# A change to a kernel

A Trainium2 kernel in Tile. Each change is traced through the code before it is run; then its result is given, and at the end why.

## The inputs

From the reference program:

~~~python
D_MODEL = 1024
BATCH = 1
SEQ = 256
DEPTH = 2
MIX_WIDTH = D_MODEL
SGU_CHUNK = 128
SGU_WIDTH = MIX_WIDTH // 2
SGU_GROUPS = 4
SGU_GROUP_DIM = SGU_WIDTH // SGU_GROUPS
ATT_WIDTH = MIX_WIDTH - SGU_WIDTH
ATT_HEAD_DIM = 64
ATT_HEADS = ATT_WIDTH // ATT_HEAD_DIM
IDX_HEADS = 4
IDX_HEAD_DIM = 64
TOPK_MAX = 256
ROPE_THETA = 500000.0
ROPE_FRACTION = 4
D_FF = 2816
Q_BLOCK = 128
RMS_EPS = 1e-6
N_MOD = 9
OFF_SGU_U = 0
OFF_SGU_V = OFF_SGU_U + SGU_WIDTH
OFF_Q = OFF_SGU_V + SGU_WIDTH
OFF_K = OFF_Q + ATT_WIDTH
OFF_V = OFF_K + ATT_WIDTH
OFF_IQ = OFF_V + ATT_WIDTH
OFF_IK = OFF_IQ + IDX_HEADS * IDX_HEAD_DIM
OFF_IW = OFF_IK + IDX_HEAD_DIM
PROJ_WIDTH = OFF_IW + IDX_HEADS
GRID_W = 64
CTX_LEN = 256
N_MIXERS = 2
N_ATTN_LAYERS = (DEPTH + N_MIXERS - 1) // N_MIXERS
N_LRU_LAYERS = DEPTH // N_MIXERS
HEAD_DIM = 64
N_HEADS = D_MODEL // HEAD_DIM
N_KV_HEADS = 4
GQA_GROUP = N_HEADS // N_KV_HEADS
WINDOW = 128
BLOCK = 128
ROPE_BASE = 10000.0
D_RNN = 1280
CONV_W = 4
def setup_inputs(seed=0):
    out = dict(first_inputs(seed))
    for name, value in second_inputs(seed + 1).items():
        if name != "x":
            out[name + "_2"] = value
    return out
def setup_inputs(seed=0):
    import zlib
    import numpy as np
    out = dict(_drawn_inputs(seed))
    spreads = {}
    factors = {'ada_b': 3.473,
     'norm_ffn1': 8.0,
     'norm_mix': 5.043,
     'sgu_b': 8.0,
     'norm_ffn2': 8.0,
     'final_norm': 8.068,
     'attn_sink_2': 64.0,
     'lru_conv_b_2': 18.49,
     'lru_b_a_2': 200.0,
     'lru_b_i_2': 200.0,
     'ada_b_2': 6.196,
     'norm_g_2': 3.566,
     'lru_w_a_2': 6.678,
     'lru_w_i_2': 3.135}
    for name, (base, spread) in spreads.items():
        noise = np.random.default_rng([zlib.crc32(name.encode()), seed]).standard_normal(out[name].shape)
        drawn = base * np.exp(spread * noise) if base else spread * noise
        out[name] = __import__('jax').numpy.asarray(drawn.astype(out[name].dtype))
    for name, factor in factors.items():
        out[name] = (out[name] * factor).astype(out[name].dtype)
    return out
~~~

## The kernel

This version passes the check below. Parts that the changes do not touch are left out, as marked.

~~~python
from contextlib import ExitStack
import numpy as np
import concourse.bass as bass
import concourse.tile as tile
from concourse import mybir
from concourse._compat import with_exitstack
F = mybir.dt.float32
FR = mybir.dt.float32r
I32 = mybir.dt.int32
AF = mybir.ActivationFunctionType
OP = mybir.AluOpType
AX = mybir.AxisListType
D = 1024
S = 256
# ... lines 15 to 52 left out
        self.fn, self.chunks, self.pe, self.needs, self.gives, self.glue = fn, chunks, pe, needs, gives, glue
class Chunk:
    def __init__(self, parts, dims, use=None, pre=None, plain=False):
        self.parts, self.dims, self.use, self.pre, self.plain = parts, dims, use, pre, plain
# ... lines 57 to 66 left out
class Builder:
    LS, LT, RAW, HI = 4, 6, 5, 5
    CG = 2
# ... lines 70 to 87 left out
    def g(self, dt=F):
        return self.p_g.tile([128, 1024], dt, name=self.name("g"), tag="g")
    def h(self, dt=F):
        return self.p_h.tile([128, 512], dt, name=self.name("h"), tag="h")
    def sm(self):
        return self.p_sm.tile([128, 32], F, name=self.name("s"), tag="s")
    def ps(self):
        return self.p_ps.tile([128, 512], F, name=self.name("ps"), tag="ps")
    def st(self, out, fn, chunks=(), pe=0.0, needs=(), gives=(), glue=False):
        out.append(Step(fn, list(chunks), pe, list(needs), list(gives), glue))
# ... lines 98 to 116 left out
        nc.scalar.copy(out=hi[:, :n], in_=ch.raw[:, :n])
# ... lines 118 to 200 left out
        self.nc.scalar.copy(out=hi, in_=src)
# ... lines 202 to 213 left out
    def setup(self):
# ... lines 215 to 218 left out
        for j, nm in enumerate(("c", "c_2", "c_ctx_2")):
            src = t[nm] if nm == "c_ctx_2" else t[nm][0]
            nc.scalar.dma_start(out=cc[8 * j:8 * j + 8, :128], in_=src.rearrange("(k p) -> k p", p=128))
        self.ident = cst[:, C_ID:C_ID + 128]
# ... lines 223 to 227 left out
        one = self.h()
# ... lines 229 to 246 left out
    def setup_vecs(self, i, parts):
        nc = self.nc
        rows = self.h()
# ... lines 250 to 259 left out
        nc.scalar.copy(out=self.vcol[i], in_=p[:, :n])
# ... lines 261 to 268 left out
        for tt in range(2):
            self.nc.sync.dma_start(out=self.xr[:, tt], in_=self.t["x"][0, tt * 128:(tt + 1) * 128, :])
    def setup_rope(self):
# ... lines 272 to 288 left out
        for out, quarter in ((self.rsin, 0.0), (self.rcos, 0.25)):
# ... lines 290 to 295 left out
            src = an[:, :16]
            for cpart in (c1, c2, c3):
                nc.vector.scalar_tensor_tensor(out=rr, in0=kk, scalar=-cpart, in1=src, op0=OP.mult, op1=OP.add)
                src = rr
# ... lines 300 to 304 left out
    def setup_ctx(self):
        nc, t = self.nc, self.t
        nc.gpsimd.dma_start(out=self.cr, in_=t["ctx_2"][0].rearrange("(t p) d -> p t d", p=128))
        self.sink = self.const(16, "sink")
        sk = t["attn_sink_2"]
        nc.gpsimd.dma_start(out=self.sink, in_=bass.AP(tensor=sk.tensor, offset=sk.offset, ap=[[0, 128], [1, 16]]))
    def setup_lru(self):
        nc, t = self.nc, self.t
        rows = self.h()
# ... lines 314 to 322 left out
        self.rows = rows
    def setup_lru2(self):
        nc, rows = self.nc, self.rows
        self.rows = None
# ... lines 327 to 354 left out
    def ada_sums(self, w, j, c0, st, bias=None):
# ... lines 356 to 382 left out
        nc, st = self.nc, {}
# ... lines 384 to 401 left out
        self.st(out, sums, pe=0.45, needs=[], gives=[((id(dst), 0), 1.5)])
        self.st(out, fin, pe=0.45, needs=[(id(dst), 0)], gives=[((id(dst), 1), 1.0)])
        return out
    def ada_row(self, w, b, j, c0, kind, dst, gain=None):
        nc, st = self.nc, {}
# ... lines 407 to 412 left out
        self.st(out, parts, gives=[((id(dst), 0), 3.0)])
# ... lines 414 to 427 left out
        self.st(out, fin, pe=0.9, needs=[(id(dst), 0)], gives=[((id(dst), 1), 1.5)])
        return out
    def ada_both(self, w, j, kind, b, g, dsts):
        nc, out, st = self.nc, [], {}
# ... lines 432 to 458 left out
        self.st(out, fin, pe=0.9, needs=[(id(dsts), 0)], gives=[((id(d), 1), 1.0) for d in dsts])
# ... lines 460 to 472 left out
        self.st(out, fn, pe=1.8, needs=[(id(src), 1)], gives=[((id(dst), 1), 1.5)])
# ... lines 474 to 485 left out
    def norm(self, x, A, SH, hT, e, vec_events=False):
        nc = self.nc
        chains, trs = [], []
        for tt in range(2):
# ... lines 490 to 496 left out
            def tr(tt=tt, st=st):
# ... lines 498 to 500 left out
                ts = slice(tt * 128, (tt + 1) * 128)
                for half in range(2):
                    p = self.blocks_T(h[:, half * 512:(half + 1) * 512], 4).rearrange("p (k t) -> p k t", k=4)
                    v = self.h().rearrange("p (k t) -> p k t", k=4)
                    for k in range(4):
                        a, b = [z[0][:, 4 * half + k:4 * half + k + 1] for z in (A, SH)]
                        if k < 2:
                            nc.vector.tensor_scalar(out=v[:, k], in0=p[:, k], scalar1=a, scalar2=b,
                                                    op0=OP.mult, op1=OP.add)
                        else:
                            nc.scalar.activation(out=v[:, k], in_=p[:, k], func=AF.Identity, scale=a, bias=b)
                    self.put_split(hT[half][:, :, ts], hT[2 + half][:, :, ts], v)
# ... lines 513 to 516 left out
    def in_pair(self, out, w, c0, hT, done, needs=(), gives=()):
        st = {}
        for h in range(2):
            ch = Chunk([(None, w[h * 512:(h + 1) * 512, c0:c0 + 256].rearrange("(k p) c -> p k c", p=128))], (4, 256))
            def fn(h=h, ch=ch):
                if h == 0:
                    st["p"] = self.ps().rearrange("p (m t) -> p m t", m=2)
                mm, p = self.nc.tensor.matmul, st["p"]
                xh, xl = hT[h], hT[2 + h]
                for m in range(2):
                    cs = slice(m * 128, (m + 1) * 128)
# ... lines 528 to 539 left out
    def tok_chunks(self, out, w, r0, nk, c0, n, src, done, needs=(), gives=()):
        st = {}
        for q in range(nk // 2):
            rows = slice(r0 + q * 256, r0 + (q + 1) * 256)
            ch = Chunk([(None, w[rows, c0:c0 + n].rearrange("(k p) c -> p k c", p=128))], (2, n))
            def fn(q=q, ch=ch):
                if q == 0:
                    st["p"] = [self.ps(), self.ps()]
                mm = self.nc.tensor.matmul
                for kk in range(2):
                    k = q * 2 + kk
                    xh, xl = src(k)
                    for tt in range(2):
                        ts = slice(tt * 128, (tt + 1) * 128)
# ... lines 554 to 561 left out
    def out_mm(self, acc, ch, ah, al, tt, first, last):
        mm = self.nc.tensor.matmul
        ts = slice(tt * 128, (tt + 1) * 128)
        for c in range(2):
            cs = slice(c * 512, (c + 1) * 512)
# ... lines 567 to 569 left out
        for c in range(2):
            cs = slice(c * 512, (c + 1) * 512)
            mm(acc[2 * tt + c], al[:, ts], ch.hi[:, cs], start=False, stop=last)
    def out_steps(self, w, order, act, e, finish, gives, tail=4):
        per, acc = [], []
        nk = len(order)
        chs = {k: Chunk([(None, w[k * 128:(k + 1) * 128, :])], (D,)) for k in order}
        def use(k, tts):
            if k == order[0] and 0 in tts:
                acc[:] = [self.ps() for _ in range(4)]
            for tt in tts:
                self.out_mm(acc, chs[k], act[k][0], act[k][1], tt, k == order[0], k == order[-1])
                if k == order[-1]:
# ... lines 583 to 585 left out
        for k in order[:nk - tail]:
            out = []
            self.st(out, lambda k=k: use(k, (0, 1)), [chs[k]], 2.65, needs=[(e, "a", k)])
            per.append(out)
        last = []
        for tt in range(2):
            for k in order[nk - tail:]:
                self.st(last, lambda tt=tt, k=k: use(k, (tt,)), [chs[k]] if tt == 0 else [], 1.32,
                        needs=[(e, "a", k)], gives=[gives(tt)] if k == order[-1] else (), glue=tt + k > order[nk - tail])
        return per, last
    def add_gated(self, x, y, tt, G):
        nc = self.nc
        for c in range(2):
            cs = slice(c * 512, (c + 1) * 512)
            u = self.h()
            nc.vector.tensor_tensor(out=u, in0=y[c], in1=G[0][:, cs], op=OP.mult)
            nc.vector.tensor_tensor(out=x[:, tt, cs], in0=x[:, tt, cs], in1=u, op=OP.add)
    def add_normed(self, x, y, tt, G):
# ... lines 604 to 608 left out
        nc.vector.tensor_tensor(out=ss[:, 2:3], in0=ss[:, 0:1], in1=ss[:, 1:2], op=OP.add)
        r = self.rstd(ss[:, 2:3])
        for c in range(2):
            cs = slice(c * 512, (c + 1) * 512)
            u = self.h()
            nc.vector.scalar_tensor_tensor(out=u, in0=y[c], scalar=r, in1=G[0][:, cs], op0=OP.mult, op1=OP.mult)
            nc.vector.tensor_tensor(out=x[:, tt, cs], in0=x[:, tt, cs], in1=u, op=OP.add)
# ... lines 616 to 618 left out
    def put_act(self, act, k, src):
        ah, al = self.act_tile()
        self.put_split(ah, al, src)
# ... lines 622 to 625 left out
        out, st = [], {}
# ... lines 627 to 636 left out
    def sqrelu_pair(self, w1, hT, act, e, i, needs):
        nc = self.nc
        out = []
        def got(p):
            r = self.h().rearrange("p (m t) -> p m t", m=2)
            nc.scalar.activation(out=r, in_=p, func=AF.Relu)
# ... lines 643 to 646 left out
    def mlp(self, pair, w_in, w_out, hT, e, finish, gives):
        n = w_out.shape[0] // 256
        act = [None] * (2 * n)
        per, last = self.out_steps(w_out, list(range(2 * n)), act, e, finish, gives)
        out = []
        for i in range(n):
# ... lines 653 to 655 left out
            if i >= 2:
                for k in (2 * i - 4, 2 * i - 3):
                    if k < 2 * n - 4:
                        out += per[k]
        return out + last
    def ctx_out(self, out, w, r0, nk, act, y, first, needs, gives):
        nc = self.nc
        def done(c):
            def fn(p):
                cs = slice(c * 512, (c + 1) * 512)
                if first and c == 0:
                    y[:] = [self.g(), self.g()]
                for tt in range(2):
                    if first:
                        nc.scalar.copy(out=y[tt][:, cs], in_=p[tt])
                    else:
                        nc.vector.tensor_tensor(out=y[tt][:, cs], in0=y[tt][:, cs], in1=p[tt], op=OP.add)
# ... lines 673 to 678 left out
    def ctx_mlp(self, w1, w2, hT, y, e):
        out = []
        n, per = DFF2 // 256, self.CG
        for g in range(n // per):
            act = [None] * (2 * per)
            for i in range(per):
                out += self.sqrelu_pair(w1[:, g * per * 256:(g + 1) * per * 256], hT, act, (e, g), i,
                                        [(e, "T", 0), (e, "T", 1)] if g + i == 0 else ())
            if g == n // per - 1:
                self.st(out, hT.clear)
            self.ctx_out(out, w2, g * per * 256, 2 * per, act, y, g == 0, [((e, g), "a", 2 * per - 1)], [((e, "y"), 1.5)])
        return out
    def rope16(self, t, n, tt):
# ... lines 692 to 703 left out
        tt_(out=x2, in0=d, in1=e, op=OP.add)
    def blocks_T(self, src, n):
        p = self.ps()
        for j in range(n):
            self.nc.tensor.transpose(p[:, j * 128:(j + 1) * 128], src[:, j * 128:(j + 1) * 128], self.ident)
        return p
    def mix(self, l, hT, e, finish, gives):
        nc, t = self.nc, self.t
        w = t["mix_w_in"][l]
        out, st = [], {}
        Q0, K0, V0, I0 = 1024, 1536, 2048, 2560
        tsl = [slice(0, 128), slice(128, 256)]
        def prep_sgu():
            raw = self.h().rearrange("p (g s) -> p g s", g=4)
            nc.gpsimd.dma_start(out=raw, in_=t["sgu_w"][l].rearrange("g t s -> t g s"))
            bs = self.h()
            b = t["sgu_b"][l]
            nc.gpsimd.dma_start(out=bs, in_=bass.AP(tensor=b.tensor, offset=b.offset, ap=[[0, 128], [1, 512]]))
            st["sw"], st["bs"] = raw, bs.rearrange("p (g s) -> p g s", g=4)
        def sgu_T():
            p = self.blocks_T(st["sw"].rearrange("p g s -> p (g s)"), 4)
# ... lines 725 to 742 stand in the diff
                i = self.h().rearrange("p (n k) -> p n k", k=64)
                nc.scalar.copy(out=i[:, :5], in_=p[tt][:, :320].rearrange("p (n k) -> p n k", k=64))
                wi = self.sm()
                nc.scalar.copy(out=wi[:, :4], in_=p[tt][:, 320:324])
                self.rope16(i, 5, tt)
                nc.vector.tensor_copy(out=i[:, 5], in_=i[:, 4])
                st["i"].append(i)
                st["wi"].append(wi)
        def got_qk(key):
            def got(p):
                st[key + "t"] = []
                for tt in range(2):
                    q = self.h().rearrange("p (n k) -> p n k", k=64)
                    nc.scalar.copy(out=q, in_=p[tt].rearrange("p (n k) -> p n k", k=64))
                    self.rope16(q, 8, tt)
                    st[key + "t"].append(q)
            return got
        def got_v(p):
            st["v"] = self.g().rearrange("p (t c) -> p t c", t=2)
            for tt in range(2):
                nc.scalar.copy(out=st["v"][:, tt], in_=p[tt])
        def got_va(p):
            st["va"] = self.g().rearrange("p (t c) -> p t c", t=2)
            for tt in range(2):
# ... lines 767 to 794 stand in the diff
            st[f"sc{tt}"] = sc
        def topk(tt):
            n = 128 * (tt + 1)
            sc = st[f"sc{tt}"]
            for r in range(8):
                m8 = self.sm()
                nc.vector.max(out=m8[:, :8], in_=sc[:, :n])
                nc.vector.match_replace(out=sc[:, :n], in_to_replace=m8[:, :8], in_values=sc[:, :n], imm_value=-BIG)
# ... lines 803 to 821 stand in the diff
            sc = st[f"sc{tt}"]
# ... lines 823 to 835 stand in the diff
            for i, pt in enumerate(P):
                nc.vector.tensor_reduce(out=mx[:, i * hp:(i + 1) * hp], in_=pt, axis=AX.X, op=OP.max)
            nc.vector.tensor_scalar(out=mx[:, 8:16], in0=mx[:, :8], scalar1=-1.0, scalar2=None, op0=OP.mult)
            for h in range(8):
                pt = P[h // hp][:, h % hp]
                nc.scalar.activation(out=pt, in_=pt, func=AF.Exp, bias=mx[:, 8 + h:9 + h], accum_out=mx[:, 16 + h:17 + h])
            nc.vector.reciprocal(out=mx[:, 24:32], in_=mx[:, 16:24])
            for h in range(8):
                pt = P[h // hp][:, h % hp]
                nc.vector.tensor_scalar(out=pt, in0=pt, scalar1=mx[:, 24 + h:25 + h], scalar2=None, op0=OP.mult)
            st[f"P{tt}"] = P
            st[f"sc{tt}"] = None
# ... lines 848 to 864 stand in the diff
            for j in range(3):
                for a in range(2):
                    rows = slice(a * 64, a * 64 + 64)
                    h = 2 * m + a
                    pt = st[f"pt{m}"][a]
                    v = st["v"][:, j // 2, h * 64:(h + 1) * 64]
                    os = slice(128, 256) if j else slice(0, 128)
                    nc.tensor.matmul(o[rows, os], v, pt[:, j * 128:(j + 1) * 128], start=j < 2, stop=j != 1,
                                     skip_group_check=True)
            st[f"pt{m}"] = None
            if m % 2 == 0:
                st["at"] = self.act_tile()
            ah, al = st["at"]
# ... lines 878 to 885 left out
        def sgu(i):
            ah, al = self.act_tile()
            mp = self.ps().rearrange("p (j c t) -> p j c t", j=2, c=2)
# ... lines 889 to 894 left out
            zz = z.rearrange("p (j c t) -> p j c t", j=2, c=2)
            for j in range(2):
                nc.vector.tensor_tensor(out=zz[:, j], in0=mp[:, j],
                                        in1=st["bs"][:, 2 * i + j, None, :].to_broadcast([128, 2, 128]), op=OP.add)
            z = z.rearrange("p (m t) -> p m t", m=2)
            nc.vector.tensor_tensor(out=z, in0=z, in1=st[f"u{i}"], op=OP.mult)
            st[f"u{i}"] = None
            self.put_act(act, 2 * i, z)
        act = [None] * 8
        ht = self.of_h(hT)
        hn = [(e, "T", 0), (e, "T", 1)]
# ... lines 906 to 921 stand in the diff
        self.st(out, lambda: scores(1), pe=3.5, needs=[E("k1"), E("qT")], gives=[(E("P1"), 10.0)])
        self.in_pair(out, w, 0, hT, got_u(0), gives=[(E("u0"), 0.8)])
        self.st(out, lambda: scores(0), pe=1.8, needs=[E("k0")], gives=[(E("P0"), 8.0)])
        self.in_pair(out, w, 256, hT, got_u(1), gives=[(E("u1"), 0.8)])
        self.st(out, hT.clear)
        self.st(out, sgu_T, pe=0.5, needs=[E("sw")], gives=[(E("swT"), 1.0)])
        self.st(out, lambda: sgu(0), pe=1.0, needs=[E("u0"), E("swT")], gives=[(E("a", j), 3.0) for j in range(2)])
        self.st(out, lambda: sgu(1), pe=1.0, needs=[E("u1")], gives=[(E("a", 2 + j), 3.0) for j in range(2)])
        for m in range(5):
            if m < 4:
                self.st(out, lambda m=m: p_T(m), pe=0.7, needs=[E("P1"), E("P0")], gives=[(E("pt", m), 1.0)])
            if m:
                self.st(out, lambda m=m - 1: pv(m), pe=0.7, needs=[E("pt", m - 1)], gives=[(E("a", 3 + m), 1.3)])
        self.st(out, st.clear)
        per, last = self.out_steps(t["mix_w_out"][l], list(range(8)), act, e, finish, gives)
        for s in per:
            out += s
        return out + last
    def rope64(self, tab, dst, src, n, tt):
# ... lines 941 to 943 left out
        w = self.h()[:, :n * 64].rearrange("p (n a b k) -> p n a b k", n=n, a=2, b=2)
        s5 = src.rearrange("p n (a b k) -> p n a b k", a=2, b=2)
        for b in range(2):
            for a in range(2):
                nc.vector.tensor_tensor(out=w[:, :, a, b], in0=s5[:, :, a, 1 - b],
                                        in1=s[:, None, a, b].to_broadcast([128, n, 16]), op=OP.mult)
        nc.vector.tensor_tensor(out=dst, in0=src, in1=c, op=OP.mult)
        nc.vector.tensor_tensor(out=dst, in0=dst, in1=w.rearrange("p n a b k -> p n (a b k)"), op=OP.add)
    def attn(self, hT, is_x, kv, e, finish, gives, y=None):
        nc, t = self.nc, self.t
        w = t["attn_w_qkv_2"][0]
# ... lines 955 to 966 stand in the diff
                nc.scalar.copy(out=v[:, tt], in_=p[tt][:, 256:512])
                kd = self.h().rearrange("p (n r k) -> p n r k", n=4, r=2)
                src = p[tt][:, :256].rearrange("p (n k) -> p n k", k=64)
                if is_x:
                    self.rope64(st["rope"], kd[:, :, 0], src, 4, tt)
                else:
                    nc.scalar.copy(out=kd[:, :, 0], in_=src)
                nc.vector.tensor_copy(out=kd[:, :, 1], in_=kd[:, :, 0])
                st["kd"].append(kd)
            kv.append((ks, v))
        def k_T():
# ... lines 978 to 986 stand in the diff
                st[f"qt{c}"] = []
                for tt in range(2):
                    q = self.h().rearrange("p (n k) -> p n k", k=64)
                    src = p[tt].rearrange("p (n k) -> p n k", k=64)
                    if is_x:
                        self.rope64(st["rope"], q, src, 8, tt)
                    else:
                        nc.scalar.copy(out=q, in_=src)
                    st[f"qt{c}"].append(q)
            return got
        def q_T(c):
            q = self.g().rearrange("p (m t) -> p m t", m=4)
            for tt in range(2):
                p = self.blocks_T(st[f"qt{c}"][tt].rearrange("p n k -> p (n k)"), 4).rearrange("p (m t) -> p m t", m=4)
                nc.scalar.activation(out=q[:, :, tsl[tt]], in_=p, func=AF.Copy, scale=0.125)
            st[f"qt{c}"] = None
            st[f"q{c}"] = q
        def scores(j, tt):
            src = kv[::-1] if is_x else kv
            n = 256 * len(src)
# ... lines 1007 to 1030 stand in the diff
                if i % per == 0:
                    P.append(self.h().rearrange("p (h k) -> p h k", k=n))
                nc.scalar.activation(out=P[-1][:, i % per], in_=banks[i // per][:, i % per], func=AF.Exp,
                                     bias=mx[:, 4 + i:5 + i], accum_out=mx[:, 12 + i:13 + i])
            nc.vector.tensor_tensor(out=mx[:, 12:16], in0=mx[:, 12:16], in1=mx[:, 8:12], op=OP.add)
            nc.vector.reciprocal(out=mx[:, 16:20], in_=mx[:, 12:16])
# ... lines 1037 to 1043 stand in the diff
                st[f"PT{j}"] = [(self.g() if is_x else self.h()).rearrange("p (k t) -> p k t", t=256) for _ in range(4)]
            for i in range(4):
                p = self.blocks_T(st[f"P{j}{tt}"][i], nk)
                pv_ = p[:, :nk * 128].rearrange("p (k t) -> p k t", t=128)
                o = st[f"PT{j}"][i][:, :nk, tsl[tt]]
                if i % 2:
                    nc.vector.tensor_copy(out=o, in_=pv_)
                else:
                    nc.scalar.copy(out=o, in_=pv_)
            st[f"P{j}{tt}"] = None
        def pv(j):
            src = kv[::-1] if is_x else kv
            nk = 2 * len(src)
            ah, al = self.act_tile()
            for mm_ in range(2):
                o = self.ps()
                for k in range(nk):
                    for a in range(2):
                        v = src[k // 2][1][:, k % 2, j * 64:(j + 1) * 64]
# ... lines 1063 to 1075 left out
        E = lambda *k: (e,) + k
        z = 1.0 if is_x else 0.5
        self.tok_chunks(out, w, 0, KT, 1024, 512, ht, got_kv, needs=[E("T", 0), E("T", 1)], gives=[(E("kt"), 5.0)])
        self.tok_chunks(out, w, 0, KT, 0, 512, ht, got_q(0), gives=[(E("q0"), 5.0)])
        self.st(out, k_T, pe=0.9, needs=[E("kt")])
        self.tok_chunks(out, w, 0, KT, 512, 512, ht, got_q(1), gives=[(E("q1"), 5.0)])
        self.st(out, lambda: q_T(0), pe=0.9, needs=[E("q0")], gives=[(E("qT0"), 1.5)])
        self.st(out, hT.clear)
        self.st(out, lambda: q_T(1), pe=0.9, needs=[E("q1")], gives=[(E("qT1"), 1.5)])
        for n in range(9):
            if n < 8:
                j, tt = n // 2, n % 2
                self.st(out, lambda j=j, tt=tt: scores(j, tt), pe=3.5 * z, needs=[E(f"qT{j // 2}"), "kv"] if is_x else
                        [E(f"qT{j // 2}")], gives=[(E("P", j, tt), 7.0)])
            if n:
                j, tt = (n - 1) // 2, (n - 1) % 2
                self.st(out, lambda j=j, tt=tt: p_T(j, tt), pe=1.8 * z, needs=[E("P", j, tt)], gives=[(E("PT", j, tt), 1.5)])
                if tt:
                    self.st(out, lambda j=j: pv(j), pe=3.3 * z, needs=[E("PT", j, 0), E("PT", j, 1)],
                            gives=[(E("a", 2 * j + i), 1.5) for i in range(2)])
# ... lines 1096 to 1099 left out
        self.st(out, clear, gives=[] if is_x else [("kv", 0.0)])
        if not is_x:
            self.ctx_out(out, t["attn_w_o_2"][0], 0, 8, act, y, True, [E("a", k) for k in range(8)], [((e, "y"), 1.0)])
            return out
        per, last = self.out_steps(t["attn_w_o_2"][0], list(range(8)), act, e, finish, gives)
        for s in per:
            out += s
        return out + last
    def lru(self, hT, is_x, carry, e, finish, gives):
        nc, t = self.nc, self.t
        w = t["lru_w_in_2"][0]
        out, st = [], {"sc": {}}
        col = lambda nm, j: self.lv[:, self.lvo[nm] + j:self.lvo[nm] + j + 1]
        act = [None] * 10
        def got_rec(n):
            def got(p):
                u = self.h().rearrange("p (m t) -> p m t", m=2)
                for m in range(2):
                    c = 2 * n + m
                    tap = lambda j: col("cw", 10 * j + c)
                    nc.vector.tensor_scalar(out=u[:, m], in0=p[:, m], scalar1=tap(2),
                                            scalar2=col("cb", c), op0=OP.mult, op1=OP.add)
                    for j, lo, hi in ((0, 2, 256), (1, 1, 256), (3, 0, 255)):
                        sh = j - 2
                        nc.vector.scalar_tensor_tensor(out=u[:, m, lo:hi], in0=p[:, m, lo + sh:hi + sh], scalar=tap(j),
                                                       in1=u[:, m, lo:hi], op0=OP.mult, op1=OP.add)
# ... lines 1126 to 1129 left out
        def gates(n, d, ch):
            def fn():
                ux = st[f"x{n}"]
                for mat, bias in ((0, "ba"), (1, "bi")):
                    if d == 0:
                        st[f"{bias}{n}"] = self.g().rearrange("p (d m t) -> p d m t", d=2, m=2)
                    p = self.ps().rearrange("p (m t) -> p m t", m=2)
                    for m in range(2):
                        cs = slice(m * 128, (m + 1) * 128)
# ... lines 1139 to 1151 left out
        def decay(n):
            r = st[f"ba{n}"]
            a = st[f"a{n}"] = self.g().rearrange("p (d m t) -> p d m t", d=2, m=2)
            for d in range(2):
                for m in range(2):
                    c = 10 * d + 2 * n + m
                    nc.scalar.activation(out=a[:, d, m], in_=r[:, d, m], func=AF.Exp, scale=self.kl[:, c:c + 1])
                    nc.scalar.activation(out=r[:, d, m], in_=r[:, d, m], func=AF.Tanh, scale=self.kl[:, 20 + c:21 + c])
        def scan(n):
            a, r, i = st.pop(f"a{n}"), st.pop(f"ba{n}"), st.pop(f"bi{n}")
            nc.scalar.activation(out=r, in_=r, func=AF.Sqrt, scale=-1.0)
            nc.vector.scalar_tensor_tensor(out=r, in0=a, scalar=1.0, in1=r, op0=OP.add, op1=OP.mult)
            nc.vector.tensor_tensor(out=i, in0=i, in1=r, op=OP.mult)
            for d in range(2):
                c0 = 10 * d + 2 * n
                for m in range(2):
                    v = (lambda z: z[:, d, m, ::-1]) if d else (lambda z: z[:, d, m])
                    nc.vector.tensor_tensor_scan(out=v(r), data0=v(a), data1=v(i), op0=OP.mult, op1=OP.add,
# ... lines 1170 to 1172 left out
            if is_x:
                y = st[f"y{n}"] = self.h().rearrange("p (m t) -> p m t", m=2)
                nc.vector.tensor_tensor(out=y, in0=r[:, 0], in1=r[:, 1], op=OP.add)
# ... lines 1176 to 1182 left out
        E = lambda *k: (e,) + k
        def rec(n):
            o = []
            self.in_pair(o, w, DRNN + n * 256, hT, got_rec(n), needs=[E("T", 0), E("T", 1)] if n == 0 else (),
                         gives=[(E("u", n), 6.0)])
            return o
        def gate_mm(n):
            o = []
            for d in range(2):
                ch = Chunk([(slice(mat, mat + 1), t[nm][0, d, n].rearrange("(k p) c -> p k c", p=128)[:, None])
                            for mat, nm in ((0, "lru_w_a_2"), (1, "lru_w_i_2"))], (2, 2, 256))
                self.st(o, gates(n, d, ch), [ch], 2.65, needs=[E("u", n)])
            return o
        def tail(n):
            o = []
            self.st(o, lambda: decay(n))
            self.st(o, lambda: scan(n), needs=["carry"] if is_x and n == 0 else (), gives=[(E("y", n), 9.0)] +
                    ([("carry", 6.0)] if not is_x and n == 4 else []))
            return o
        def gate(n):
            o = []
            self.in_pair(o, w, n * 256, hT, got_gate(n), needs=[E("y", n)],
                         gives=[(E("a", 2 * n + j), 3.0) for j in range(2)])
# ... lines 1206 to 1222 left out
        per, last = self.out_steps(t["lru_w_out_2"][0], list(range(10)), act, e, finish, gives)
        for s in per:
            out += s
        return out + last
    def build(self, upto=99):
# ... lines 1228 to 1233 left out
        for l in range(2):
            for j, nm in enumerate(("ffn1", "mix", "ffn2")):
                w, b = t["ada_w"][l], ("ada_b", "ada_b1")[l]
                A, SH, G = cell(), cell(), cell()
                steps = (self.ada_cols(w, 3 * j + 1, 0, "scale", (b, 3 * j + 1), ("norm_" + nm, l), A) +
                         [None] + self.ada_cols(w, 3 * j, 0, "copy", (b, 3 * j), None, SH))
                steps = [steps[:steps.index(None)], steps[steps.index(None) + 1:],
                         self.ada_row(w, t["ada_b"][l], 3 * j + 2, 0, "copy" if nm == "mix" else "half", G)]
                xs.append(((A, SH, G), steps, nm, l))
        cs = []
        for l in range(2):
            for j, nm in enumerate(("attn" if l == 0 else "lru", "mlp")):
                w, ng = t["ada_w_2"][l], t["norm_g_2"][l]
                b, g = "ada_b_2", f"norm_g_2{l}"
                A, SH, G, cA, cSH, cG, gx, gc = [cell() for _ in range(8)]
                if (l, j) == (1, 1):
                    steps = [self.ada_cols(w, 3 * j + 1, 8, "scale", (b, 6 * l + 3 * j + 1), (g, 2 * j), A),
                             self.ada_cols(w, 3 * j, 8, "copy", (b, 6 * l + 3 * j), None, SH)]
                else:
                    steps = [self.ada_both(w, 3 * j + 1, "scale", (b, 6 * l + 3 * j + 1), (g, 2 * j), (A, cA)),
                             self.ada_both(w, 3 * j, "copy", (b, 6 * l + 3 * j), None, (SH, cSH))]
                if l == 0:
                    steps.append(self.ada_both(w, 3 * j + 2, "copy", (b, 3 * j + 2), (g, 2 * j + 1), (gx, gc)))
                else:
                    steps.append(self.ada_row(w, t["ada_b_2"][l], 3 * j + 2, 8, "gate", G, ng[2 * j + 1]))
                xs.append(((A, SH, G, gx), steps, nm, l))
                cs.append(((cA, cSH, cG, gc), nm))
        cs.pop()
        fill = []
        for i, ((A, SH, G, gc), nm) in enumerate(cs):
# ... lines 1264 to 1286 left out
        self.st(main, self.load_x, gives=[(("x0", "x", 0), 0.0), (("x0", "x", 1), 0.0)])
        main += self.adas(*vec(0, "AS"))
        late, late2 = [], []
        self.st(late, self.vecs_late, pe=0.3)
        self.st(late, self.setup_rope)
        self.st(late, self.setup_ctx, gives=[(("c0", "x", 0), 4.0), (("c0", "x", 1), 4.0)])
        self.st(late, self.setup_lru)
        for i in range(n):
            cells, _, nm, l = xs[i]
# ... lines 1296 to 1335 left out
        for tt in range(2):
# ... lines 1337 to 1343 left out
        for tt in range(2):
# ... lines 1345 to 1372 left out
~~~

## The check

Each version is built for the chip and then run in the instruction-level simulator with its race detector on. The run must end, and the outputs must be finite and agree with the reference within bounds. A version can fail by a data race, a semaphore race, a deadlock, NaN or inf, wrong values, a read of memory that it has not written, or a refusal by the build. The simulator fills memory that was never written with NaN and refuses most reads of bytes that still belong to an earlier tile. Tile gives a tile its slot at its first write; tiles of one tag take their slots in the order in which the code first writes them, while other ready work may be reordered; a deadlock over slots is found when the kernel is built.

## Change 1, to the kernel above

~~~diff
--- before.py
+++ after.py
@@ -725,18 +725,6 @@
             wT = st["sw"] = self.h().rearrange("p (g s) -> p g s", g=4)
             nc.vector.scalar_tensor_tensor(out=wT, in0=self.up[:, None, :].to_broadcast([128, 4, 128]), scalar=0.0,
                                            in1=p.rearrange("p (g s) -> p g s", g=4), op0=OP.is_ge, op1=OP.mult)
-        def prep_i():
-            ik = self.h().rearrange("p (a k) -> p a k", a=2)
-            nc.gpsimd.memset(ik[64:128, 0], 0.0)
-            nc.gpsimd.memset(ik[0:64, 1], 0.0)
-            st["ik"] = ik
-        def prep_k():
-            st["k"] = []
-            for _ in range(2):
-                k = self.g().rearrange("p (m a k) -> p m a k", m=2, a=2)
-                nc.gpsimd.memset(k[64:128, :, 0], 0.0)
-                nc.gpsimd.memset(k[0:64, :, 1], 0.0)
-                st["k"].append(k)
         def got_i(p):
             st["i"], st["wi"] = [], []
             for tt in range(2):
@@ -767,28 +755,30 @@
                 nc.scalar.activation(out=st["va"][:, tt], in_=p[tt], func=AF.Gelu)
         def idx_T():
             st["iq"] = self.h().rearrange("p (m t) -> p m t", m=2)
+            st["ik"] = self.h()
             for tt in range(2):
                 i = st["i"][tt].rearrange("p n k -> p (n k)")
                 p = self.blocks_T(i, 3)
                 nc.scalar.copy(out=st["iq"][:, :, tsl[tt]], in_=p[:, :256].rearrange("p (m t) -> p m t", m=2))
-                nc.vector.tensor_copy(out=st["ik"][0:64, 0, tsl[tt]], in_=p[0:64, 256:384])
-                nc.vector.tensor_copy(out=st["ik"][64:128, 1, tsl[tt]], in_=p[64:128, 256:384])
+                nc.scalar.copy(out=st["ik"][:, tsl[tt]], in_=p[:, 256:384])
             st["i"] = None
         def idx_score(tt):
             n = 128 * (tt + 1)
             sc = self.h()
+            ps = [self.ps().rearrange("p (m k) -> p m k", m=2) for _ in range(2)]
             for m in range(2):
-                p = self.ps().rearrange("p (a k) -> p a k", a=2)
                 for a in range(2):
-                    nc.tensor.matmul(p[:, a, :n], st["iq"][:, m, tsl[tt]], st["ik"][:, a, :n], start=True, stop=True)
-                r = self.h().rearrange("p (a k) -> p a k", a=2)
-                nc.scalar.activation(out=r[:, :, :n], in_=p[:, :, :n], func=AF.Relu)
-                for a in range(2):
+                    rows = slice(a * 64, a * 64 + 64)
+                    nc.tensor.matmul(ps[a][:, m, :n], st["iq"][rows, m, tsl[tt]], st["ik"][rows, :n], start=True, stop=True)
+            for a in range(2):
+                r = self.h().rearrange("p (m k) -> p m k", m=2)
+                nc.scalar.activation(out=r[:, :, :n], in_=ps[a][:, :, :n], func=AF.Relu)
+                for m in range(2):
                     wi = st["wi"][tt][:, 2 * m + a:2 * m + a + 1]
                     if m + a == 0:
-                        nc.vector.tensor_scalar(out=sc[:, :n], in0=r[:, a, :n], scalar1=wi, scalar2=None, op0=OP.mult)
+                        nc.vector.tensor_scalar(out=sc[:, :n], in0=r[:, m, :n], scalar1=wi, scalar2=None, op0=OP.mult)
                     else:
-                        nc.vector.scalar_tensor_tensor(out=sc[:, :n], in0=r[:, a, :n], scalar=wi, in1=sc[:, :n],
+                        nc.vector.scalar_tensor_tensor(out=sc[:, :n], in0=r[:, m, :n], scalar=wi, in1=sc[:, :n],
                                                        op0=OP.mult, op1=OP.add)
             dg = sc[:, n - 128:n]
             nc.vector.tensor_tensor(out=dg, in0=dg, in1=self.low, op=OP.add)
@@ -803,19 +793,13 @@
             nc.vector.tensor_scalar(out=sc[:, :n], in0=sc[:, :n], scalar1=-1e38, scalar2=NEG, op0=OP.is_gt, op1=OP.mult)
             dg = sc[:, n - 128:n]
             nc.vector.tensor_tensor(out=dg, in0=dg, in1=self.low, op=OP.add)
-        def k_T():
+        def heads_T(key, scale):
+            z = self.g().rearrange("p (m t) -> p m t", m=4)
             for tt in range(2):
-                p = self.blocks_T(st["kt"][tt].rearrange("p n k -> p (n k)"), 4).rearrange("p (m t) -> p m t", m=4)
-                for j in range(2):
-                    nc.vector.tensor_copy(out=st["k"][j][0:64, :, 0, tsl[tt]], in_=p[0:64, 2 * j:2 * j + 2])
-                    nc.scalar.copy(out=st["k"][j][64:128, :, 1, tsl[tt]], in_=p[64:128, 2 * j:2 * j + 2])
-            st["kt"] = None
-        def q_T():
-            st["q"] = self.g().rearrange("p (m t) -> p m t", m=4)
-            for tt in range(2):
-                p = self.blocks_T(st["qt"][tt].rearrange("p n k -> p (n k)"), 4).rearrange("p (m t) -> p m t", m=4)
-                nc.scalar.activation(out=st["q"][:, :, tsl[tt]], in_=p, func=AF.Copy, scale=0.125)
-            st["qt"] = None
+                p = self.blocks_T(st[key + "t"][tt].rearrange("p n k -> p (n k)"), 4).rearrange("p (m t) -> p m t", m=4)
+                nc.scalar.activation(out=z[:, :, tsl[tt]], in_=p, func=AF.Copy, scale=scale)
+            st[key] = z
+            st[key + "t"] = None
         def scores(tt):
             n = 128 * (tt + 1)
             per = 512 // n
@@ -823,13 +807,14 @@
             P = [self.g().rearrange("p (h k) -> p h k", k=n) for _ in range(tt + 1)]
             hp = 1024 // n
             mx = self.sm()
-            for b in range(8 // per):
-                p = self.ps().rearrange("p (h k) -> p h k", k=n)
-                for j in range(per):
-                    h = b * per + j
-                    m, a = h // 2, h % 2
-                    nc.tensor.matmul(p[:, j], st["q"][:, m, tsl[tt]], st["k"][m // 2][:, m % 2, a, :n],
+            ps = [self.ps().rearrange("p (h k) -> p h k", k=n) for _ in range(8 // per)]
+            half = len(ps) // 2
+            for i in range(4):
+                for a in range(2):
+                    rows = slice(a * 64, a * 64 + 64)
+                    nc.tensor.matmul(ps[a * half + i // per][:, i % per], st["q"][rows, i, tsl[tt]], st["k"][rows, i, :n],
                                      start=True, stop=True)
+            for b, p in enumerate(ps):
                 h0 = b * per
                 nc.vector.tensor_tensor(out=P[h0 // hp][:, h0 % hp:h0 % hp + per], in0=p,
                                         in1=sc[:, None, :n].to_broadcast([128, per, n]), op=OP.add)
@@ -848,17 +833,13 @@
         def p_T(m):
             st[f"pt{m}"] = []
             for a in range(2):
-                h = 2 * m + a
                 p = self.ps()
-                P0, P1 = st["P0"][0], st["P1"][h // 4]
-                nc.tensor.transpose(p[:, 0:128], P0[:, h], self.ident)
-                nc.tensor.transpose(p[:, 128:256], P1[:, h % 4, 0:128], self.ident)
-                nc.tensor.transpose(p[:, 256:384], P1[:, h % 4, 128:256], self.ident)
+                P0, P1 = st["P0"][0], st["P1"][a]
+                nc.tensor.transpose(p[:, 0:128], P0[:, 4 * a + m], self.ident)
+                nc.tensor.transpose(p[:, 128:256], P1[:, m, 0:128], self.ident)
+                nc.tensor.transpose(p[:, 256:384], P1[:, m, 128:256], self.ident)
                 pt = self.h()
-                if a:
-                    nc.vector.tensor_copy(out=pt[:, :384], in_=p[:, :384])
-                else:
-                    nc.scalar.copy(out=pt[:, :384], in_=p[:, :384])
+                nc.scalar.copy(out=pt[:, :384], in_=p[:, :384])
                 st[f"pt{m}"].append(pt)
         def pv(m):
             o = self.ps()
@@ -906,16 +887,14 @@
         E = lambda *k: (e,) + k
         self.tok_chunks(out, w, 0, KT, I0, 324, ht, got_i, needs=hn, gives=[(E("i"), 4.5)])
         self.tok_chunks(out, w, 0, KT, K0, 512, ht, got_qk("k"), gives=[(E("kt"), 5.5)])
-        self.st(out, prep_i)
         self.st(out, idx_T, pe=0.7, needs=[E("i")], gives=[(E("iT"), 1.5)])
         self.tok_chunks(out, w, 0, KT, Q0, 512, ht, got_qk("q"), gives=[(E("qt"), 5.5)])
         self.st(out, lambda: idx_score(1), pe=2.0, needs=[E("iT")])
         self.st(out, lambda: idx_score(0), pe=1.0)
-        self.st(out, prep_k)
         self.st(out, lambda: topk(1), gives=[(E("k1"), 9.0)])
-        self.st(out, k_T, pe=0.9, needs=[E("kt")])
+        self.st(out, lambda: heads_T("k", 1.0), pe=0.9, needs=[E("kt")])
         self.tok_chunks(out, w, 0, KT, V0, 512, ht, got_v)
-        self.st(out, q_T, pe=0.9, needs=[E("qt")], gives=[(E("qT"), 1.2)])
+        self.st(out, lambda: heads_T("q", 0.125), pe=0.9, needs=[E("qt")], gives=[(E("qT"), 1.2)])
         self.st(out, lambda: topk(0), gives=[(E("k0"), 6.0)])
         self.st(out, prep_sgu, gives=[(E("sw"), 4.0)])
         self.tok_chunks(out, w, 0, KT, 512, 512, ht, got_va)
@@ -955,12 +934,7 @@
         out, st = [], {}
         tsl = [slice(0, 128), slice(128, 256)]
         def got_kv(p):
-            ks = []
-            for _ in range(2):
-                k = self.g().rearrange("p (m a k) -> p m a k", m=2, a=2)
-                nc.gpsimd.memset(k[64:128, :, 0], 0.0)
-                nc.gpsimd.memset(k[0:64, :, 1], 0.0)
-                ks.append(k)
+            ks = self.g().rearrange("p (j t) -> p j t", j=4)
             v = self.h().rearrange("p (t c) -> p t c", t=2)
             st["kd"] = []
             for tt in range(2):
@@ -978,9 +952,7 @@
             ks = kv[-1][0]
             for tt in range(2):
                 p = self.blocks_T(st["kd"][tt].rearrange("p n r k -> p (n r k)"), 4).rearrange("p (m t) -> p m t", m=4)
-                for j in range(2):
-                    nc.vector.tensor_copy(out=ks[j][0:64, :, 0, tsl[tt]], in_=p[0:64, 2 * j:2 * j + 2])
-                    nc.scalar.copy(out=ks[j][64:128, :, 1, tsl[tt]], in_=p[64:128, 2 * j:2 * j + 2])
+                nc.scalar.copy(out=ks[:, :, tsl[tt]], in_=p)
             st["kd"] = None
         def got_q(c):
             def got(p):
@@ -1007,24 +979,25 @@
             per = 512 // n
             mx = self.sm()
             banks = []
-            for b in range(4 // per):
-                p = self.ps().rearrange("p (h k) -> p h k", k=n)
-                for i in range(per):
-                    h = 4 * j + b * per + i
-                    m, a = h // 2, h % 2
-                    q = st[f"q{m // 4}"][:, m % 4, tsl[tt]]
-                    for s, (ks, _) in enumerate(src):
-                        nc.tensor.matmul(p[:, i, s * 256:(s + 1) * 256], q, ks[j // 2][:, j % 2, a],
-                                         start=True, stop=True)
+            banks = [self.ps().rearrange("p (h k) -> p h k", k=n) for _ in range(4 // per)]
+            at = lambda i: (i % 2 * (2 // per) + i // 2 // per, i // 2 % per)
+            for s, (ks, _) in enumerate(src):
+                for i in range(4):
+                    m, rows = (4 * j + i) // 2, slice(i % 2 * 64, i % 2 * 64 + 64)
+                    b, c = at(i)
+                    nc.tensor.matmul(banks[b][:, c, s * 256:(s + 1) * 256], st[f"q{m // 4}"][rows, m % 4, tsl[tt]],
+                                     ks[rows, j], start=True, stop=True)
+            order = sorted(range(4), key=at)
+            for b, p in enumerate(banks):
                 if is_x:
                     o = p[:, 0, (1 - tt) * 128:(2 - tt) * 128]
                     nc.vector.tensor_tensor(out=o, in0=o, in1=self.up if tt else self.low, op=OP.add)
                 nc.vector.tensor_reduce(out=mx[:, b * per:(b + 1) * per], in_=p, axis=AX.X, op=OP.max)
-                banks.append(p)
-            sk = self.sink[:, 4 * j:4 * j + 4]
-            nc.vector.tensor_tensor(out=mx[:, 0:4], in0=mx[:, 0:4], in1=sk, op=OP.max)
+            sk = self.sink[:, 4 * j:4 * j + 4].rearrange("p (m a) -> p a m", a=2)
+            sq = lambda z: z.rearrange("p (a m) -> p a m", a=2)
+            nc.vector.tensor_tensor(out=sq(mx[:, 0:4]), in0=sq(mx[:, 0:4]), in1=sk, op=OP.max)
             nc.vector.tensor_scalar(out=mx[:, 4:8], in0=mx[:, 0:4], scalar1=-1.0, scalar2=None, op0=OP.mult)
-            nc.vector.tensor_tensor(out=mx[:, 8:12], in0=sk, in1=mx[:, 4:8], op=OP.add)
+            nc.vector.tensor_tensor(out=sq(mx[:, 8:12]), in0=sk, in1=sq(mx[:, 4:8]), op=OP.add)
             nc.scalar.activation(out=mx[:, 8:12], in_=mx[:, 8:12], func=AF.Exp)
             P = []
             for i in range(4):
@@ -1037,7 +1010,9 @@
             for i in range(4):
                 pt = P[i // per][:, i % per]
                 nc.vector.tensor_scalar(out=pt, in0=pt, scalar1=mx[:, 16 + i:17 + i], scalar2=None, op0=OP.mult)
-            st[f"P{j}{tt}"] = [P[i // per][:, i % per] for i in range(4)]
+            st[f"P{j}{tt}"] = [None] * 4
+            for i, h in enumerate(order):
+                st[f"P{j}{tt}"][h] = P[i // per][:, i % per]
         def p_T(j, tt):
             nk = 4 if is_x else 2
             if tt == 0:
~~~

### Trace

1. Hunks in order.
- `prep_i` and `prep_k` go: their Pool memsets, one h tile and two g tiles.
- `idx_T`: `st["ik"]` becomes a plain [128, 512] h tile, filled by one scalar copy per `tt`. `idx_score`: two PSUM tiles indexed by `a`, 64-row matmuls, loops reordered.
- `heads_T` replaces `k_T` and `q_T`; each call takes one g tile.
- `scores` (mix): all banks made first, 64-row matmuls, a new head order in `P`. `p_T` (mix): indices follow; evacuation all on ScalarE.
- Step list: two prep steps dropped, two lambdas changed.
- `got_kv`: one g tile, viewed [128, 4, 256]. `k_T` (attn): one copy per `tt`.
- `scores` (attn): 64-row matmuls, `at`, `order`, sink views, and the list handed on to `p_T`.

2. Do both halves of `ik` hold the index key? `nc.vector.tensor_copy(out=i[:, 5], in_=i[:, 4])` puts the key in slots 4 and 5, columns 256:384 of the flattened tile. `blocks_T(i, 3)` transposes those into `p[:, 256:384]`, so partitions 0:64 and 64:128 each carry it. `nc.scalar.copy(out=st["ik"][:, tsl[tt]], in_=p[:, 256:384])` runs for `tt` 0 and 1, filling columns 0:256. Readers use `[rows, :n]` with n at most 256, and `idx_score` follows `idx_T` in the list. The absent zeros are not needed: the contraction now covers only the 64 rows of one head.

3. Are the 64-row operands legal? `st["iq"][rows, m, tsl[tt]]` is [64, 128] and `st["ik"][rows, :n]` is [64, n]; both start at partition 0 or both at 64, and the Trainium skill's TensorE page places a row tile by the operands' start partition among 0/32/64/96. The output spans 128 partitions from 0, at most 256 fp32 columns per matmul, inside one bank. Legal.

4. With a=0 and a=1 now on different row tiles, can they write one bank together? The skill's PSUM page says that different row tiles may not access one bank at the same time, and queue order alone does not prevent it. In `idx_score` the bank is `ps[a]`: a=0 always writes `ps[0]`, a=1 always `ps[1]`. Separate tiles, and a PSUM tile is padded to a bank, so no clash there.

5. Same question in mix `scores(1)`: n=256, per=2, four banks, half=2. i=0 gives banks 0 and 2, slot 0; i=1 gives 0 and 2, slot 1; i=3 gives 1 and 3, slot 1. a=0 keeps to {0,1}, a=1 to {2,3}. `scores(0)`: n=128, per=4, two banks, half=1; i//4=0, so bank a, slots 0 to 3. Every slot is written once, every bank wholly filled. Disjoint again.

6. Same question in attn: `at = lambda i: (i % 2 * (2 // per) + i // 2 // per, i // 2 % per)`. For x, n=512, per=1: i=0,1,2,3 go to banks 0,2,1,3, slot 0. For ctx, n=256, per=2: (0,0), (1,0), (0,1), (1,1). Parity picks the row tile, and no bank sees both parities. The two `s` matmuls of one head share a bank and a row tile. Each has `start=True`; that clears written bits, not data, and nothing accumulates, so an earlier column half survives.

7. A bank reused by a later step on the other row tile: the new tile gets the slot only after the old one's readers, which themselves wait for the old matmuls. Ordered through the evacuation.

8. Does the mix head order stay consistent? `P` is filled by h0=b*per. For tt=1, b=2 holds a=1, i=0,1, and h0=4 lands in `P[1][:, 0:2]`; b=3 lands in `P[1][:, 2:4]`. So `P1[a][m]`. For tt=0, hp=8 and b=1 lands at 4:8, so `P0[4a+m]`. `p_T` reads `P0[:, 4 * a + m]` and `st["P1"][a]` at `m`, then appends in order of a. `pv` takes `pt{m}[a]` with h=2m+a and the matching `v` columns. The `mx` entries follow the position, used with the same h in max, exp and scale. Indices agree.

9. Who writes `st["q"]` and `st["k"]`? `got_qk(key)` fills `st["kt"]` and `st["qt"]`; `heads_T` reads `st[key + "t"]` and sets `st[key]`. Block i, rows a*64 holds head 2i+a for both. Both lambdas precede `scores`, and the scale 0.125 sits on q alone. All 256 token columns are written over `tt`. The names resolve.

10. Index weights: `wi` column 2m+a matches `ps[a][:, m]`. The first trip a=0, m=0 writes `sc`; then heads 2, 1, 3 add. Only fp32 summation order changes. Could that flip a key at the edge of the selection? Rounding-level ties could; nothing printed makes this more than a small risk.

11. Attn keys: `kd` holds each of the four kv heads twice (r=0 and 1), so transposed block j holds head j in both halves, and `ks[:, :, tsl[tt]]` takes all four blocks. `ks[rows, j]` is [64, 256]. Query head 4j+i sits in block (4j+i)//2, half i%2, as the code says. `kv.append((ks, v))` comes before `k_T` writes, but `k_T` precedes every `scores` in the list. For x, `kv[::-1]` gives x first, ctx second, and the "kv" event guards ctx. The printed `pv` uses only element 1.

12. Sink order: `sorted(range(4), key=at)` gives [0, 2, 1, 3] for per=1 and for per=2. `mx` is by bank position, hence heads 0,2,1,3. `sk` viewed "p a m" yields 2m+a at position 2a+m, the same order. `sq` views of `mx` are contiguous and have matching shape [128, 2, 2]. The exp, row sum and reciprocal stay positional; then `st[f"P{j}{tt}"][h] = P[i // per][:, i % per]` restores head order for `p_T`. The mask adds to slot 0 of each x bank, per=1, so all four heads get it.

13. Could slots deadlock? g demand falls: one tile for mix k instead of two, one per kv instead of two. The h count is unchanged (`iq`, `ik`), with `iq` now first written before `ik`. PSUM: mix `scores(1)` holds four banks inside one step, written 0,2,1,3 and read 0,1,2,3. Their readers need no later PE work of the same step: the adds need `sc` from `topk` and the P tiles. Attn `scores` for x already held four banks in `banks` until the exps, and `out_steps` holds four accumulators. Across steps a projection holds two. The pool count and the step scheduler are in lines left out, so this stays the main uncertainty.

14. Weighing: no certain fault appears. Row-tile bank sharing would have been the natural error, and it is closed by `ps[a]`, `ps[a * half + i // per]` and `at`. The riskiest new access is the x `scores` matmul pair on rows 0:64 and 64:128, closed by `at` sending parity 1 to banks 2 and 3. Residual risks are slot pressure in PSUM and reordered sums before the top-k. The forecast is a pass.

Verdict before the run: it passes the check (chance of passing: 87 in 100).

### Result

The version passed the check.

## Why change 1 passed

A near version failed with a data race:

~~~text
PsumBankConflict: PSUM bank conflict (core 0): PE WRITE(ps543_3039) and the earlier PE WRITE(ps543_3039) both use PSUM bank 1, partitions 0-31, and nothing orders them: the earlier instruction is PE instruction #1680 and engine PE is only synchronized with PE instructions through #1631. PSUM collision: two Tensor Engine matmuls from different row tiles (stationary operands at SBUF partitions 0 and 64, tiling mode 64x128) write the same PSUM bank quadrant (partitions 0-127 and 0-127) without ordering. The PE array runs different row tiles of one tiling mode concurrently; on trn2 this is NRT error 1004 (PSUM_COLLISION) at 4 or more fp32 columns per matmul and silently wrong sums at 1-2 columns [cut]
~~~

From that version to this one (the hunks that bear on the fault; 2 others are left out):

~~~diff
--- before.py
+++ after.py
@@ -766,17 +766,18 @@
             n = 128 * (tt + 1)
             sc = self.h()
+            ps = [self.ps().rearrange("p (m k) -> p m k", m=2) for _ in range(2)]
             for m in range(2):
-                p = self.ps().rearrange("p (a k) -> p a k", a=2)
                 for a in range(2):
                     rows = slice(a * 64, a * 64 + 64)
-                    nc.tensor.matmul(p[:, a, :n], st["iq"][rows, m, tsl[tt]], st["ik"][rows, :n], start=True, stop=True)
-                r = self.h().rearrange("p (a k) -> p a k", a=2)
-                nc.scalar.activation(out=r[:, :, :n], in_=p[:, :, :n], func=AF.Relu)
-                for a in range(2):
+                    nc.tensor.matmul(ps[a][:, m, :n], st["iq"][rows, m, tsl[tt]], st["ik"][rows, :n], start=True, stop=True)
+            for a in range(2):
+                r = self.h().rearrange("p (m k) -> p m k", m=2)
+                nc.scalar.activation(out=r[:, :, :n], in_=ps[a][:, :, :n], func=AF.Relu)
+                for m in range(2):
                     wi = st["wi"][tt][:, 2 * m + a:2 * m + a + 1]
                     if m + a == 0:
-                        nc.vector.tensor_scalar(out=sc[:, :n], in0=r[:, a, :n], scalar1=wi, scalar2=None, op0=OP.mult)
+                        nc.vector.tensor_scalar(out=sc[:, :n], in0=r[:, m, :n], scalar1=wi, scalar2=None, op0=OP.mult)
                     else:
-                        nc.vector.scalar_tensor_tensor(out=sc[:, :n], in0=r[:, a, :n], scalar=wi, in1=sc[:, :n],
+                        nc.vector.scalar_tensor_tensor(out=sc[:, :n], in0=r[:, m, :n], scalar=wi, in1=sc[:, :n],
                                                        op0=OP.mult, op1=OP.add)
             dg = sc[:, n - 128:n]
@@ -807,10 +808,12 @@
             hp = 1024 // n
             mx = self.sm()
-            for b in range(8 // per):
-                p = self.ps().rearrange("p (h k) -> p h k", k=n)
-                for j in range(per):
-                    h = b * per + j
-                    m, rows = h // 2, slice(h % 2 * 64, h % 2 * 64 + 64)
-                    nc.tensor.matmul(p[:, j], st["q"][rows, m, tsl[tt]], st["k"][rows, m, :n], start=True, stop=True)
+            ps = [self.ps().rearrange("p (h k) -> p h k", k=n) for _ in range(8 // per)]
+            half = len(ps) // 2
+            for i in range(4):
+                for a in range(2):
+                    rows = slice(a * 64, a * 64 + 64)
+                    nc.tensor.matmul(ps[a * half + i // per][:, i % per], st["q"][rows, i, tsl[tt]], st["k"][rows, i, :n],
+                                     start=True, stop=True)
+            for b, p in enumerate(ps):
                 h0 = b * per
                 nc.vector.tensor_tensor(out=P[h0 // hp][:, h0 % hp:h0 % hp + per], in0=p,
@@ -978,22 +980,23 @@
             mx = self.sm()
             banks = []
-            for b in range(4 // per):
-                p = self.ps().rearrange("p (h k) -> p h k", k=n)
-                for i in range(per):
-                    h = 4 * j + b * per + i
-                    m, rows = h // 2, slice(h % 2 * 64, h % 2 * 64 + 64)
-                    q = st[f"q{m // 4}"][rows, m % 4, tsl[tt]]
-                    for s, (ks, _) in enumerate(src):
-                        nc.tensor.matmul(p[:, i, s * 256:(s + 1) * 256], q, ks[rows, j],
-                                         start=True, stop=True)
+            banks = [self.ps().rearrange("p (h k) -> p h k", k=n) for _ in range(4 // per)]
+            at = lambda i: (i % 2 * (2 // per) + i // 2 // per, i // 2 % per)
+            for s, (ks, _) in enumerate(src):
+                for i in range(4):
+                    m, rows = (4 * j + i) // 2, slice(i % 2 * 64, i % 2 * 64 + 64)
+                    b, c = at(i)
+                    nc.tensor.matmul(banks[b][:, c, s * 256:(s + 1) * 256], st[f"q{m // 4}"][rows, m % 4, tsl[tt]],
+                                     ks[rows, j], start=True, stop=True)
+            order = sorted(range(4), key=at)
+            for b, p in enumerate(banks):
                 if is_x:
                     o = p[:, 0, (1 - tt) * 128:(2 - tt) * 128]
                     nc.vector.tensor_tensor(out=o, in0=o, in1=self.up if tt else self.low, op=OP.add)
                 nc.vector.tensor_reduce(out=mx[:, b * per:(b + 1) * per], in_=p, axis=AX.X, op=OP.max)
-                banks.append(p)
-            sk = self.sink[:, 4 * j:4 * j + 4]
-            nc.vector.tensor_tensor(out=mx[:, 0:4], in0=mx[:, 0:4], in1=sk, op=OP.max)
+            sk = self.sink[:, 4 * j:4 * j + 4].rearrange("p (m a) -> p a m", a=2)
+            sq = lambda z: z.rearrange("p (a m) -> p a m", a=2)
+            nc.vector.tensor_tensor(out=sq(mx[:, 0:4]), in0=sq(mx[:, 0:4]), in1=sk, op=OP.max)
             nc.vector.tensor_scalar(out=mx[:, 4:8], in0=mx[:, 0:4], scalar1=-1.0, scalar2=None, op0=OP.mult)
-            nc.vector.tensor_tensor(out=mx[:, 8:12], in0=sk, in1=mx[:, 4:8], op=OP.add)
+            nc.vector.tensor_tensor(out=sq(mx[:, 8:12]), in0=sk, in1=sq(mx[:, 4:8]), op=OP.add)
             nc.scalar.activation(out=mx[:, 8:12], in_=mx[:, 8:12], func=AF.Exp)
             P = []
~~~

In three places two heads' products now come from 64-row operands at partitions 0 and 64, that is from different row tiles. Row tiles may not write one bank together, and PE queue order does not separate them. The rule is on the Trainium skill's PSUM page, and the message repeats it.

The passing version ties the bank to parity. `idx_score` writes `ps[a][:, m, :n]`. Mix `scores` writes `ps[a * half + i // per]`: banks 0, 1 against 2, 3 at n=256, and 0 against 1 at n=128. Attention uses `at`: heads 0, 2, 1, 3 take banks 0, 1, 2, 3 for x, and for ctx even heads take bank 0 and odd heads bank 1.

The near version kept 64-row operands but put both parities in one tile: `p[:, a, :n]`, and `p[:, j]` with `rows` from `h % 2`. In attention `p[:, i, ...]` shares a bank only for ctx (per=2); at per=1 each head had its own. The message reports two unordered PE writes to one tile, stationary at partitions 0 and 64, mode 64x128. It does not say which of these sites.

The kernel before the change shared banks safely, because its zero-padded 128-row operands gave a single row tile.

On a chip. No chip run of this version is shown, and a pass in the simulator leaves that open.

The trace in hindsight. The forecast was right. Steps 4 to 6 decided it: they raised the row-tile question and recounted banks for every shape, and the near version's message confirms that this was the real risk. Step 13 rested on the left-out pool count and step scheduler; the pass settles that doubt, so the slots suffice. It also settles step 10: the new summing order 0, 2, 1, 3 did not move the selection beyond the bounds on the inputs checked. Step 12's head order is borne out by the values.

To carry over. To carry over: when a zero-padded contraction is split into 64-row matmuls at partitions 0 and 64, recount the PSUM bank of each output for every shape: where the two row tiles run in one tiling mode and their outputs share a partition quadrant, they need separate banks unless something else, such as a wait or an explicit drain, orders their writes, since PE queue order does not.
